# Gated causal convolution block, then forget-gated attention with paged sample decoding

A Trainium2 kernel in Tile, and a series of changes to it. Each change is traced through the code, then its result is given.

The kernel first runs a gated depthwise convolution over 1024 prompt tokens and 8 sample tokens, normalises and gates it into `act`, and projects it in two 512-column halves with `out_tile`, adding the residual and keeping the rows in `x1_scr`. The projections split their operands into a high and a low F32R part, so each projected tile is a sum of partial products gathered in one PSUM bank. The second block projects q, k, v and the gate from the normalised `act` (now called `na`), while the generators in `later_work` (`page_gates`, `keys`, `softmax`, `values` and others), stepped by `pump2`, serve the samples from cache pages fetched through a page table. Prompt attention runs in two passes, `first` and `second`, and a last block applies the output projection. Tile derives all semaphores from the accesses, and tiles of one tag share the slots given by `bufs`.

## The inputs

The reference program's inputs, by name, type and shape:

~~~text
x_prompt: float32 [1, 1024, 1024]
x_sample: float32 [8, 1, 1024]
state_conv: float32 [1, 8, 30, 1024]
cache_k: float32 [80, 128, 16, 64]
cache_v: float32 [80, 128, 16, 64]
cache_logf: float32 [80, 128, 16]
page_table: int32 [8, 8]
a_norm: float32 [1, 1024]
a_w_in: float32 [1, 1024, 3072]
a_conv_w: float32 [1, 31, 1024]
a_conv_b: float32 [1, 1024]
a_ln_g: float32 [1, 1024]
a_ln_b: float32 [1, 1024]
a_w_out: float32 [1, 1024, 1024]
kv_norm: float32 [1024]
kv_w: float32 [1024, 2064]
kv_fb: float32 [16]
k_norm: float32 [64]
b_norm: float32 [1, 1024]
b_w_in: float32 [1, 1024, 2048]
q_norm: float32 [1, 64]
b_w_out: float32 [1, 1024, 1024]
~~~

## The kernel

This version passes the check below. Parts that the changes do not touch are left out, as marked.

~~~python
import math
from contextlib import ExitStack
import concourse.bass as bass
import concourse.tile as tile
from concourse import bass_utils, mybir
from concourse.masks import make_identity
from concourse._compat import with_exitstack
F32 = mybir.dt.float32
F32R = mybir.dt.float32r
BF16 = mybir.dt.bfloat16
I32 = mybir.dt.int32
AF = mybir.ActivationFunctionType
ALU = mybir.AluOpType
AX = mybir.AxisListType
PSUM = bass.MemoryType.PSUM
DRAM = bass.MemoryType.DRAM
P = 128
D = 1024
T = 1024
NS = 8
TA = T + NS
KT = D // P
NH = 16
HD = 64
CW = 31
NPG = 8
EPS = 1e-6
CH = [(0, 264), (264, 384), (648, 384)]
CEARLY = 2
FW = 30 + TA
# ... lines 31 to 37 left out
NPOOL = (NP0, NP1, NP2, NP3, NP4, NP4, NP6, NP7)
CSPLIT = 4
NF = 28
APACE0 = (1, 4, 4)
APACE = (4, 5, 4)
ZPACE = 3
SPAST = 0
NX0 = 1
PSB = 4
PSC = 2
LCH = [(0, 128), (128, 128), (256, 256), (512, 256), (768, 256), (1024, 8)]
EARLY = {(13, 0): "a0", (15, 0): "b0"}
ORDER = "g0 a1 a2 o0 b1 a3 b2 o1 a4 b3 o2 a5 b4 o3 b5 o4 o5"
XNP = (2,)
XPC = 4
XPA = 4
CV0 = 512
XB = 8
XA = 4
WB = 5
NLAG = 1
AVB = 2
KINDS = (0, 0, 1, 1, 2, 2, 3, 3)
QNB = 5
FOLDG = 7
AP0 = 4
AP1 = 4
AP2 = 4
# ... lines 66 to 68 left out
APUMP = (AP0, AP1, AP2, AP3, AP4, AP5)
ZPUMP = 6
VDVE = 4
TLAG = 3
KHB = 6
TNB = 2
QORD = tuple(range(8))
PS_S = 3
PS_O = 1
PTB = 3
PHB = 4
VHB = 2
LAGW = 3
PLO = ((0, 2), (1, 6), (1, 0))
OBANK = 0
DEXP = 1
DLO = 1
EXB = 2
TBB = 1
LEAD = 14
W0E = 2
THR = 2
CHQ = 1
QW = 2
TPOS = 0
QT = 1
QK = 0
QV = 0
QZ = 0
SMF = ()
SMS = ()
PS_Q = 1
MAN = ""
WPRI = 1
WOPRI = 1
START = "w0 n0 t0 w1 n1 n2"
X0V = 1
DLS = 0
DLT = 1
VSP = (0, 4)
PAT = "FSFSFSFFSFSFSF"
def f32(ap):
    return ap.bitcast(F32)
def f32r(ap):
    return ap.bitcast(F32R)
@with_exitstack
def tile_step(ctx, tc, xt, st, stT, vecs, cwT, win, wout, wqkv, wf, wbo, hvec, qgf, ck, cv, cf, pt,
              y_p, y_s, conv_p, conv_s, k_p, v_p, lf_p, k_s, v_s, lf_s):
    nc = tc.nc
    V, S, G, PE, SY = nc.vector, nc.scalar, nc.gpsimd, nc.tensor, nc.sync
    cst = ctx.enter_context(tc.tile_pool(name="cst", bufs=1))
    drm = ctx.enter_context(tc.tile_pool(name="drm", bufs=1, space=DRAM))
    vec = cst.tile([P, KT, 6], F32, name="vec")
    SY.dma_start(out=vec, in_=vecs.rearrange("p (k v) -> p k v", k=KT))
    ident = cst.tile([P, P], F32, name="ident")
    make_identity(nc, ident)
    ones = cst.tile([P, P], F32, name="ones")
    V.memset(ones, 1.0)
    eps_t = cst.tile([P, 1], F32, name="eps_t")
    V.memset(eps_t, EPS)
    def table(name):
        tc.keep_in_program_order(S.preload_act_table_set(name))
    x1_scr = drm.tile([TA, D], F32, name="x1_scr")
    z_scr = drm.tile([KT, P, T], F32, name="z_scr")
    qt_scr = drm.tile([2, D, T], F32, name="qt_scr")
    kt_scr = drm.tile([2, D, T], F32, name="kt_scr")
    c_scr = drm.tile([NH, 10, T], F32, name="c_scr")
    l_scr = drm.tile([NH, 2, 2, 512], F32, name="l_scr")
    qs_scr = drm.tile([NS, D], F32, name="qs_scr")
    hv = cst.tile([P, 2 * HD], F32, name="hv")
    SY.dma_start(out=hv, in_=hvec)
    qg = cst.tile([P, 3], F32, name="qg")
# ... lines 141 to 143 left out
    upper = cst.tile([P, P], F32, name="upper")
    G.affine_select(out=upper, in_=ones, pattern=[[1, P]], compare_op=ALU.is_ge, fill=0.0, base=0, channel_multiplier=-1)
    after = cst.tile([P, P], F32, name="after")
    V.tensor_tensor(out=after, in0=ones, in1=upper, op=ALU.subtract)
    onec = cst.tile([P, 2 * NS - 1], F32, name="onec")
    V.memset(onec, 0.0)
    V.memset(onec[:, NS - 1:NS], 1.0)
    identr = cst.tile([P, P], F32R, name="identr")
    V.tensor_copy(out=identr, in_=ident)
    maskt = cst.tile([P, P], BF16, name="maskt")
    V.memset(maskt, 0.0)
    G.affine_select(out=maskt, in_=maskt, pattern=[[1, P]], compare_op=ALU.is_ge, fill=-1e30, base=0, channel_multiplier=-1)
    identb = cst.tile([P, P], BF16, name="identb")
    make_identity(nc, identb)
    maskb = cst.tile([P, P], BF16, name="maskb")
    V.memset(maskb, 0.0)
    G.affine_select(out=maskb, in_=maskb, pattern=[[-1, P]], compare_op=ALU.is_ge, fill=-1e30, base=0, channel_multiplier=1)
    xs = cst.tile([P, KT, 40], F32R, name="xs")
    V.memset(f32(xs), 0.0)
    def pool_copy(out, in_):
        G.tensor_scalar(out=out, in0=in_, scalar1=1.0, scalar2=1.0, op0=ALU.mult, op1=ALU.mult)
    def token_rstd(v, v2, y, a):
        if v2 is not None:
            V.tensor_tensor(out=v, in0=v, in1=v2, op=ALU.add)
        V.tensor_scalar(out=v, in0=v, scalar1=1.0 / D, scalar2=EPS, op0=ALU.mult, op1=ALU.add)
        S.activation(out=y, in_=v, func=AF.Ln)
        S.activation(out=y, in_=y, func=AF.Exp, scale=-0.5)
        V.scalar_tensor_tensor(out=a, in0=y, scalar=-0.5, in1=y, op0=ALU.mult, op1=ALU.mult)
        V.tensor_tensor(out=a, in0=a, in1=v, op=ALU.mult)
        V.scalar_tensor_tensor(out=v, in0=a, scalar=1.5, in1=y, op0=ALU.add, op1=ALU.mult)
    def rsqrt_small(sp, v, n, pn, out):
        i = sp.tile([P, n], F32, tag="rq", name="rq_i")
        V.tensor_scalar(out=i[:pn].bitcast(I32), in0=v.bitcast(I32), scalar1=1, scalar2=None, op0=ALU.logical_shift_right)
        y = sp.tile([P, n], F32, tag="rq", name="rq_y")
        V.tensor_scalar(out=y[:pn].bitcast(I32), in0=i[:pn].bitcast(I32), scalar1=-1.0, scalar2=float(0x5F3759DF), op0=ALU.mult, op1=ALU.add)
        for it in range(3):
            a = sp.tile([P, n], F32, tag="rq", name="rq_a")
            V.scalar_tensor_tensor(out=a[:pn], in0=y[:pn], scalar=-0.5, in1=y[:pn], op0=ALU.mult, op1=ALU.mult)
            V.tensor_tensor(out=a[:pn], in0=a[:pn], in1=v, op=ALU.mult)
            y2 = out if it == 2 else sp.tile([P, n], F32, tag="rq", name="rq_y")[:pn]
            V.scalar_tensor_tensor(out=y2, in0=a[:pn], scalar=1.5, in1=y[:pn], op0=ALU.add, op1=ALU.mult)
            y = y2
    pN = ctx.enter_context(tc.tile_pool(name="N", bufs=2))
    class Act:
        def __init__(self, name):
            self.h, self.l = [pN.tile([P, KT, TA], F32R, tag="act", name=name + x) for x in "hl"]
        def hi(self, k, o, n):
            return self.h[:, k, o:o + n]
        def lo(self, k, o, n):
            return self.l[:, k, o:o + n]
    def proj(ps, w, act, o, n):
        wh, wl = w
        for k in range(KT):
            ks = slice(k * P, (k + 1) * P)
            PE.matmul(ps[:, :n], wh[:, ks], act.hi(k, o, n), start=(k == 0), stop=False)
            PE.matmul(ps[:, :n], wh[:, ks], act.lo(k, o, n), start=False, stop=False)
            PE.matmul(ps[:, :n], wl[:, ks], act.hi(k, o, n), start=False, stop=(k == KT - 1))
    with ExitStack() as pa:
        pF = pa.enter_context(tc.tile_pool(name="F", bufs=NF))
        sm = pa.enter_context(tc.tile_pool(name="smA", bufs=4))
        pk = pa.enter_context(ExitStack())
        psB = pk.enter_context(tc.tile_pool(name="psB", bufs=PSB, space=PSUM))
        psC = pk.enter_context(tc.tile_pool(name="psC", bufs=PSC, space=PSUM))
        wk = pk.enter_context(tc.tile_pool(name="wkA", bufs=3))
        xb = [XA]
        def half(name):
            return wk.tile([P, 512], F32, tag="x", name=name, bufs=xb[0])
        def ft(name, dt=F32):
            return pF.tile([P, FW], dt, tag="F", name=name)
        def bank(name):
            return psB.tile([P, 512], F32, tag="b", name=name)
        def wload(src, name):
            raw = ft(name + "r")
            SY.dma_start(out=raw[:, :1024], in_=src)
            return raw
        def wcut(raw, name, eng=None):
            wh, wl = ft(name + "h", F32R), ft(name + "l", F32R)
            S.copy(out=wh[:, :1024], in_=raw[:, :1024])
            (eng or V).tensor_tensor(out=wl[:, :1024], in0=raw[:, :1024], in1=f32(wh[:, :1024]), op=ALU.subtract)
            return wh, wl
        def wsplit(src, name):
            return wcut(wload(src, name), name)
        table("natural_log_exp_and_others")
        act = Act("act")
        xts = {}
        def xload(ci):
            o, n = CH[ci]
            xts[ci] = []
            for t0 in range(o, o + n, P):
                tn = min(P, o + n - t0)
                x = ft("x")
                SY.dma_start(out=x[:tn, :D], in_=xt[t0:t0 + tn])
                xts[ci].append((t0 - o, tn, x))
        def xnorm(ci):
            for _, tn, x in xts[ci]:
                sq, v, y = half("sq").bitcast(BF16), sm.tile([P, 1], F32, tag="xv", name="xv"), sm.tile([P, 2], F32, tag="xy", name="xy")
                S.activation(out=sq[:tn, :D], in_=x[:tn, :D], func=AF.Square, accum_out=v[:tn])
                token_rstd(v[:tn], None, y[:tn, 0:1], y[:tn, 1:2])
                (G if ci in XNP else V).tensor_scalar(out=x[:tn, :D], in0=x[:tn, :D], scalar1=v[:tn], scalar2=None, op0=ALU.mult)
        def xturn(ci):
            o, n = CH[ci]
            for k in range(KT):
                if ci == CO[0] and k >= XPC:
                    ps = psC.tile([P, 1024], F32, tag="acc", name="xps")
# ... lines 248 to 257 left out
        CO = [0, 1, 2]
# ... lines 259 to 271 left out
        cw = sm.tile([P, KT, CW], F32, name="cw", bufs=1)
        SY.dma_start(out=cw, in_=cwT.rearrange("p (k j) -> p k j", k=KT))
        cvo = ft("cvo")[:CW - 1 + NS, :D]
        def conv(c, u, lo, hi):
            m, npool = hi - lo, NPOOL[c]
            y = ys[c] = u
            acc = psC.tile([P, 1024], F32, tag="acc", name="acc")[:, :m]
# ... lines 279 to 298 left out
        def stats(ci):
# ... lines 300 to 302 left out
            mv = sm.tile([P, 2, 2], F32, tag="mv", name="mv")
# ... lines 304 to 306 left out
            for ti, (t0, tn) in enumerate(toks):
                s6 = sm.tile([P, 2, 6], F32, tag="s6", name="s6")
# ... lines 309 to 318 left out
            ve = sm.tile([P, 2], F32, tag="ve", name="ve")
            V.tensor_scalar(out=ve[:, :nt], in0=mv[:, :nt, 1], scalar1=EPS, scalar2=None, op0=ALU.add)
            rs = sm.tile([P, 2], F32, tag="lrs", name="lrs")
            rsqrt_small(sm, ve[:, :nt], nt, P, rs[:, :nt])
            nm = sm.tile([P, 2], F32, tag="lnm", name="lnm")
# ... lines 324 to 330 left out
            yield 0
        def swish(ci):
            o, n = LCH[ci]
            for c in range(KT):
                pb = bank("lnb")
                for t0, tn, yn in yns[ci]:
                    PE.transpose(pb[:, t0 - o:t0 - o + tn], yn[c // 4][:tn, c % 4 * P:(c % 4 + 1) * P], ident[:tn, :tn])
                S.activation(out=ys[c][:, o:o + n], in_=pb[:, :n], func=AF.Silu, scale=vec[:, c, 2:3], bias=vec[:, c, 3:4])
                if c % 4 == 3:
                    yield 0
        def gated(ci):
            o, n = LCH[ci]
            for c in range(KT):
                y, z = ys[c][:, o:o + n], zs[c][:, o:o + n]
                V.tensor_tensor(out=z, in0=y, in1=z, op=ALU.mult)
                S.copy(out=act.hi(c, o, n), in_=z)
                (G if c % 2 else V).tensor_tensor(out=act.lo(c, o, n), in0=z, in1=f32(act.hi(c, o, n)), op=ALU.subtract)
            yield 0
# ... lines 349 to 351 left out
        def pump(n):
            n *= T
            lane = 0
            while n > 0 and work:
                lane = 1 - lane if len(work) > 1 and work[1][0] not in (0, work[0][0]) else 0
                try:
                    n -= next(work[lane][1])
                except StopIteration:
                    work.pop(lane)
        rd = sm.tile([P, KT, NS], F32, name="rd", bufs=1)
        def sample_past():
            for hf in range(2):
                t = ft("stt")
                SY.dma_start(out=t[:, :960], in_=stT[:, hf * 960:(hf + 1) * 960])
                for c in range(hf * 4, hf * 4 + 4):
                    pr = wk.tile([P, NS, CW - 1], F32, tag="pr", name="pr", bufs=1)
                    V.tensor_tensor(out=pr, in0=t[:, (c % 4) * 240:(c % 4 + 1) * 240].rearrange("p (s j) -> p s j", s=NS), in1=cw[:, c, 0:CW - 1].unsqueeze(1).broadcast_to([P, NS, CW - 1]), op=ALU.mult)
                    V.tensor_reduce(out=rd[:, c], in_=pr, axis=AX.X, op=ALU.add)
                    V.tensor_scalar(out=rd[:, c], in0=rd[:, c], scalar1=vec[:, c, 1:2], scalar2=None, op0=ALU.add)
        def wrows(hf, k):
            raw = half("wro")
            SY.dma_start(out=raw, in_=wout[k][:, hf * 512:(hf + 1) * 512])
            w = ft("wo", F32R)
            S.copy(out=w[:, 0:512], in_=raw)
            (G if k % 2 else V).tensor_tensor(out=w[:, 512:1024], in0=raw, in1=f32(w[:, 0:512]), op=ALU.subtract)
            return w
        ends = []
        def end_rows():
            c, u = ends.pop()
            pt_ = bank("pt_")
            PE.transpose(pt_[:CW - 1 + NS, :P], u[:, T:FW], ident)
            return S.copy(out=cvo[:, c * P:(c + 1) * P], in_=pt_[:CW - 1 + NS, :P])
        tiles = [(c + KT, c) for c in range(KT)] + [(2 * KT + c,) for c in range(KT)]
        nxt = w0
        for i, cols in enumerate(tiles):
# ... lines 387 to 394 left out
            for oi, ci in enumerate(CO):
                o, n = CH[ci]
                if i < KT:
# ... lines 398 to 406 left out
                    sg = wk.tile([P, 384], F32, tag="w", name="sg", bufs=WB)
# ... lines 408 to 448 left out
        wk = pk.enter_context(tc.tile_pool(name="wkT", bufs=3, reuse_waits="tile"))
        psB = pk.enter_context(tc.tile_pool(name="psT8", bufs=8, space=PSUM, reuse_waits="tile"))
        na = act
        tsum = sm.tile([P, 9], F32, name="tsum", bufs=1)
        V.memset(tsum, 0.0)
        toks = [(t, t * P, min(P, TA - t * P)) for t in range(9)]
        xb[0] = XB
        def out_tile(hf, t, t0, tn, w):
            cs = slice(hf * 512, (hf + 1) * 512)
            ps = bank("po")
            for k in range(KT):
                yh, yl = act.hi(k, t0, tn), act.lo(k, t0, tn)
                PE.matmul(ps[:tn], yh, w[k][:, 0:512], start=(k == 0), stop=False)
                PE.matmul(ps[:tn], yh, w[k][:, 512:1024], start=False, stop=False)
                PE.matmul(ps[:tn], yl, w[k][:, 0:512], start=False, stop=(k == KT - 1))
            x1 = half("x1")
            SY.dma_start(out=x1[:tn], in_=xt[t0:t0 + tn, cs])
            V.tensor_tensor(out=x1[:tn], in0=ps[:tn], in1=x1[:tn], op=ALU.add)
            SY.dma_start(out=x1_scr[t0:t0 + tn, cs], in_=x1[:tn])
            S.activation(out=ps[:tn], in_=x1[:tn], func=AF.Square, accum_out=(tsum if hf == 0 else tsb)[:tn, t:t + 1])
            return x1
        def normed(t, t0, tn, x1b):
            x1a = half("x1a")
            SY.dma_start(out=x1a[:tn], in_=x1_scr[t0:t0 + tn, 0:512])
            v, y, a = [sm.tile([P, 1], F32, tag="tv", name=nm) for nm in ("tv", "ty", "ta")]
            V.tensor_copy(out=v[:tn], in_=tsum[:tn, t:t + 1])
            token_rstd(v[:tn], tsb[:tn, t:t + 1], y[:tn], a[:tn])
            for hf, x in ((0, x1a), (1, x1b)):
                xn = half("xn")
                S.activation(out=xn[:tn], in_=x[:tn], func=AF.Copy, scale=v[:tn])
                ps = bank("pn")
                for q in range(4):
                    PE.transpose(ps[:, q * P:q * P + tn], xn[:tn, q * P:(q + 1) * P], ident[:tn, :tn])
                src = ps.rearrange("p (q t) -> p q t", q=4)[:, :, 0:tn]
                hi, lo = [z[:, hf * 4:hf * 4 + 4, t0:t0 + tn] for z in (act.h, act.l)]
                S.copy(out=hi, in_=src)
                V.tensor_tensor(out=lo, in0=src, in1=f32(hi), op=ALU.subtract)
        for x in ORDER.split():
            ci = int(x[1:])
            if x[0] == "o":
                for t in toks:
                    if LCH[ci][0] <= t[1] < sum(LCH[ci]):
                        out_tile(0, *t, wo)
            else:
                for f in {"a": (stats,), "b": (swish, gated), "g": (gated,)}[x[0]]:
                    for _ in f(ci):
                        pass
        wo = [wrows(1, k) for k in range(KT)]
        table("natural_log_exp_and_others")
        tsb = sm.tile([P, 9], F32, name="tsb", bufs=1)
# ... lines 499 to 503 left out
        for x in prev:
            normed(*x)
    def heads(ap):
        return ap.rearrange("p (h d) -> p h d", d=HD)
    def over_d(ap, pn, nh):
        return ap.unsqueeze(2).broadcast_to([pn, nh, HD])
    def over_h(ap, pn, nh):
        return ap.unsqueeze(1).broadcast_to([pn, nh, HD])
    pD = ctx.enter_context(tc.tile_pool(name="D", bufs=1, reuse_waits="tile"))
    lg = pD.tile([P, 1024], F32, name="lg")
    oT = pD.tile([P, KT, NS], F32, name="oT")
    V.memset(oT, 0.0)
    zS = pD.tile([P, KT, NS], F32, name="zS")
    pti = pD.tile([1, NS * NPG], I32, name="pti")
    SY.dma_start(out=pti, in_=pt.rearrange("(o a) b -> o (a b)", o=1))
    fetched = []
    def fetch(i, *pairs):
        def row():
            return bass.ds(SY.value_load(pti[0:1, i:i + 1], min_val=0, max_val=ck.shape[0] - 1), 1)
        if len(fetched) < 6:
            r = row()
        else:
            with tc.issue_after(fetched[-6].ins):
                r = row()
        for out, src, cs in pairs:
            last = SY.dma_start(out=out, in_=src[r].rearrange("o p c -> (o p) c")[:, cs])
        fetched.append(last)
    later_work = []
    def pump2(n):
        while n > 0 and later_work:
            try:
                next(later_work[0])
                n -= 1
            except StopIteration:
                later_work.pop(0)
    with ExitStack() as pb:
        pW = pb.enter_context(tc.tile_pool(name="W", bufs=1, reuse_waits="tile"))
        wk = pb.enter_context(tc.tile_pool(name="wkB", bufs=2, reuse_waits="tile"))
        sm = pb.enter_context(tc.tile_pool(name="smB", bufs=4, reuse_waits="tile"))
        psB = pb.enter_context(tc.tile_pool(name="psB1", bufs=8, space=PSUM, reuse_waits="tile"))
        def bank(name):
            return psB.tile([P, 512], F32, tag="b", name=name)
        def big(name, dt=F32):
            return pW.tile([P, TA], dt, tag="big", name=name, bufs=3)
        for k in range(KT):
            V.tensor_copy(out=xs[:, k, 0:NS], in_=f32(na.hi(k, T, NS)))
            V.tensor_copy(out=xs[:, k, 32:40], in_=f32(na.lo(k, T, NS)))
        wfr = wk.tile([P, 512], F32, tag="hsq", name="wfr")[:, 0:128].rearrange("p (k h) -> p k h", k=KT)
        SY.dma_start(out=wfr, in_=wf.rearrange("p (k h) -> p k h", k=KT))
        wfs = sm.tile([P, KT, 48], F32R, name="wfs", bufs=1)
        V.memset(f32(wfs), 0.0)
        for k in range(KT):
            S.activation(out=wfs[:, k, 0:NH], in_=wfr[:, k], func=AF.Copy, scale=vec[:, k, 4:5])
            V.scalar_tensor_tensor(out=wfs[:, k, 32:48], in0=wfr[:, k], scalar=vec[:, k, 4:5], in1=f32(wfs[:, k, 0:NH]), op0=ALU.mult, op1=ALU.subtract)
        lf = sm.tile([P, 9, NH], F32, name="lf", bufs=1)
        def gates():
            lfx = big("lfx")
            yield
            for o, n in CH:
                ps = bank("pf")
                for k in range(KT):
                    PE.matmul(ps[0:48, :n], wfs[:, k], na.hi(k, o, n), start=(k == 0), stop=False)
                    PE.matmul(ps[0:48, :n], wfs[:, k], na.lo(k, o, n), start=False, stop=(k == KT - 1))
                t = wk.tile([NH, 384], F32, tag="hsq", name="lft")
                S.copy(out=t[:, :n], in_=ps[32:48, :n])
                V.scalar_tensor_tensor(out=lfx[0:NH, o:o + n], in0=ps[0:NH, :n], scalar=qg[0:NH, 1:2], in1=t[:, :n], op0=ALU.add, op1=ALU.add)
                yield
            pl = bank("pl")
            for i in range(9):
                tn = min(P, TA - i * P)
                PE.transpose(pl[:tn, i * NH:(i + 1) * NH], lfx[0:NH, i * P:i * P + tn], ident[:NH, :NH])
            yield
            lw = big("lgw")
            x, e, d, sv, s2 = [lw[:, i * 144:(i + 1) * 144].rearrange("p (a b) -> p a b", a=9) for i in range(5)]
# ... lines 578 to 621 left out
        def wpieces(src, gain, eng=SY):
            ws = []
            for k in range(KT):
                raw = pW.tile([P, 512], F32, tag="wraw", name="wraw", bufs=3)
                eng.dma_start(out=raw, in_=src[k])
                w = pW.tile([P, 1024], F32R, tag="wp", name="wp", bufs=15)
                S.activation(out=w[:, 0:512], in_=raw, func=AF.Copy, scale=vec[:, k, gain:gain + 1])
                V.scalar_tensor_tensor(out=w[:, 512:1024], in0=raw, scalar=vec[:, k, gain:gain + 1], in1=f32(w[:, 0:512]), op0=ALU.mult, op1=ALU.subtract)
                ws.append(w)
            return ws
        rows_s = [qs_scr, k_s.rearrange("s o h d -> s (o h d)"), v_s.rearrange("s o h d -> s (o h d)")]
        def sample_rows(kind):
            t = big("qkv"[kind] + "s")[0:NS, 0:D]
            SY.dma_start(out=t, in_=rows_s[kind])
            return t
        def head_rstd(src, pn, nh, out):
            n = nh * HD
            sq = wk.tile([P, 512], F32, tag="hsq", name="hsq")
            v = sm.tile([P, 8], F32, tag="hv", name="hvv")
            y = sm.tile([P, 8], F32, tag="hv", name="hvy")
            a = sm.tile([P, 8], F32, tag="hv", name="hva")
# ... lines 643 to 651 left out
        def token_tile(kind, half, t, ps):
            cs = slice(half * 512, (half + 1) * 512)
            if kind == 2:
                vo = wk.tile([P, 512], F32, tag="qn", name="vo", bufs=QNB)
# ... lines 656 to 658 left out
            qn = wk.tile([P, 512], F32, tag="qn", name="qn", bufs=QNB)
            S.copy(out=qn, in_=ps)
            r = sm.tile([P, 8], F32, tag="hr", name="hr")
# ... lines 662 to 664 left out
            if kind:
                kn = wk.tile([P, 512], F32, tag="kn", name="kn", bufs=1)
# ... lines 667 to 670 left out
        def turned():
            dst, gain, half, t, qn = turn.pop(0)
            ps = bank("ptq")
            for q in range(4):
                PE.transpose(ps[:, q * P:(q + 1) * P], qn[:, q * P:(q + 1) * P], ident)
            hi, lo = [wk.tile([P, 512], F32R, tag="tn", name=nm, bufs=TNB) for nm in ("tnh", "tnl")]
            S.activation(out=hi, in_=ps, func=AF.Copy, scale=gain)
            V.scalar_tensor_tensor(out=lo, in0=ps, scalar=gain, in1=f32(hi), op0=ALU.mult, op1=ALU.subtract)
            for i, x in ((0, hi), (1, lo)):
                (S if QT > i else SY).dma_start(out=dst[i].rearrange("(q p) t -> p q t", p=P)[:, half * 4:half * 4 + 4, t * P:(t + 1) * P], in_=f32(x).rearrange("p (q t) -> p q t", q=4))
        def sample(kind, half, ws):
            cs = slice(half * 512, (half + 1) * 512)
            ps = bank("pss")
            for k in range(KT):
                PE.matmul(ps[0:40], xs[:, k], ws[k][:, 0:512], start=(k == 0), stop=False)
                PE.matmul(ps[0:40], xs[:, k], ws[k][:, 512:1024], start=False, stop=(k == KT - 1))
            t = wk.tile([NS, 512], F32, tag="qn", name="st", bufs=QNB)
            S.copy(out=t, in_=ps[32:40])
            src = wk.tile([NS, 512], F32, tag="qn", name="sr", bufs=QNB)
            V.tensor_tensor(out=src, in0=ps[0:NS], in1=t, op=ALU.add)
            if kind < 2:
                r = sm.tile([P, 8], F32, tag="hr", name="hrs")
                head_rstd(src, NS, 8, r[:NS])
                V.tensor_tensor(out=heads(src), in0=heads(src), in1=over_d(r[:NS], NS, 8), op=ALU.mult)
                g = hv[:NS, HD:] if kind == 0 else hv[:NS, 0:HD]
                V.tensor_tensor(out=heads(src), in0=heads(src), in1=over_h(g, NS, 8), op=ALU.mult)
            SY.dma_start(out=rows_s[kind][:, cs], in_=src)
        def keys(half):
            cs = slice(half * 512, (half + 1) * 512)
            for s_ in range(NS):
                qb = pW.tile([P, 512], F32, tag="qb", name="qb", bufs=2)
                SY.dma_start(out=qb, in_=qs_scr[s_:s_ + 1, cs].broadcast_to([P, 512]))
                for g in range(NPG):
                    i = s_ * NPG + g
                    kt = pW.tile([P, 512], F32, tag="kh", name="kh", bufs=KHB)
                    fetch(i, (kt, ck, cs))
                    (V if g % 4 == 3 else G).tensor_tensor(out=kt, in0=kt, in1=qb, op=ALU.mult)
                    V.tensor_reduce(out=lg[:, i * NH + half * 8:i * NH + half * 8 + 8], in_=heads(kt), axis=AX.X, op=ALU.add)
                    yield
        fl = pW.tile([P, 1024], F32, name="fl")
        def page_gates():
            npool = cf.shape[0]
            cp = [big("cp") for _ in range(2)]
            for x in range(2):
                SY.dma_start(out=cp[x][:npool, 0:1024], in_=cf.rearrange("n p h -> n (p h)")[:, x * 1024:(x + 1) * 1024])
            ptf = sm.tile([1, NS * NPG], F32, name="ptf", bufs=1)
            V.tensor_copy(out=ptf, in_=pti)
            pg = bank("pgt")
            PE.matmul(pg[:, 0:NS * NPG], ones[0:1, :], ptf, start=True, stop=True)
            PE.matmul(pg[:, 64:65], upper, ones[:, 0:1], start=True, stop=True)
            num = sm.tile([P, 1], F32, name="num", bufs=1)
            V.tensor_scalar(out=num, in0=pg[:, 64:65], scalar1=-1.0, scalar2=None, op0=ALU.add)
            oh = sm.tile([P, NS * NPG], F32, name="oh", bufs=1)
            V.tensor_scalar(out=oh, in0=pg[:, 0:NS * NPG], scalar1=num, scalar2=None, op0=ALU.is_equal)
            yield
            fl3 = fl.rearrange("p (i h) -> p h i", h=NH)
            for q in range(2):
                ps = bank("pgl")
                for h in range(8):
                    for x in range(2):
                        PE.matmul(ps[x * 64:x * 64 + 64, h * 64:h * 64 + 64], cp[x][:, 0:1024].rearrange("p (r h) -> p r h", h=NH)[:npool, :, q * 8 + h], oh[:npool], start=True, stop=True)
                S.copy(out=fl3[:, q * 8:q * 8 + 8], in_=ps.rearrange("p (h i) -> p h i", h=8))
                yield
        bias = [None]
        def page_bias():
            yield from [None] * 4
            fl4 = fl[:, 0:1024].rearrange("p (s g h) -> p s g h", s=NS, g=NPG)
            later = big("later")
            la4 = later[:, 0:1024].rearrange("p (s g h) -> p s g h", s=NS, g=NPG)
            V.memset(la4[:, :, NPG - 1], 0.0)
            for g in range(NPG - 2, -1, -1):
                V.tensor_tensor(out=la4[:, :, g], in0=la4[:, :, g + 1], in1=fl4[:, :, g + 1], op=ALU.add)
            dl = big("dl")
            V.tensor_tensor(out=dl[0:NS, 0:1024].rearrange("p (s g h) -> p s g h", s=NS, g=NPG),
                            in0=lf[:NS, 8].unsqueeze(1).unsqueeze(1).broadcast_to([NS, NS, NPG, NH]),
                            in1=ident[:NS, :NS].unsqueeze(2).unsqueeze(3).broadcast_to([NS, NS, NPG, NH]), op=ALU.mult)
            b = bias[0] = big("bias")
            for hf in range(2):
                yield from [None] * 4
                cs = slice(hf * 512, (hf + 1) * 512)
                pb_ = bank("pb")
                PE.matmul(pb_, after, fl[:, cs], start=True, stop=False)
                PE.matmul(pb_, ones, later[:, cs], start=False, stop=False)
                PE.matmul(pb_, ones[0:NS, :], dl[0:NS, cs], start=False, stop=True)
                S.copy(out=b[:, cs], in_=pb_)
        def spread(src, name):
            dm = sm.tile([NS, NS, NH], F32, tag="dm", name="dm" + name, bufs=2)
            V.tensor_tensor(out=dm, in0=src.unsqueeze(1).broadcast_to([NS, NS, NH]), in1=ident[:NS, :NS].unsqueeze(2).broadcast_to([NS, NS, NH]), op=ALU.mult)
            return dm.rearrange("p s h -> p (s h)")
        def softmax():
            V.tensor_tensor(out=lg, in0=lg, in1=bias[0][:, 0:1024], op=ALU.add)
            qk, ks = sample_rows(0), sample_rows(1)
            ln = sm.tile([NS, NH], F32, name="lnew", bufs=1)
# ... lines 764 to 766 left out
            m1 = sm.tile([P, NS], F32, name="m1", bufs=1)
# ... lines 768 to 775 left out
            mx = sm.tile([NS, NH], F32, name="mx", bufs=1)
# ... lines 777 to 781 left out
            yield from [None] * 2
            pm = bank("pm3")
            PE.matmul(pm[:, 0:P], ones[0:NS, :], mm, start=True, stop=True)
            mb = sm.tile([P, P], F32, tag="mb", name="mb", bufs=2)
            V.tensor_copy(out=mb, in_=pm[:, 0:P])
            lg4 = lg.rearrange("p (s g h) -> p s g h", s=NS, g=NPG)
            def over_g(ap):
                return ap.rearrange("p (s h) -> p s h", s=NS).unsqueeze(2).broadcast_to([P, NS, NPG, NH])
            V.tensor_tensor(out=lg4, in0=lg4, in1=over_g(mb), op=ALU.subtract)
            S.activation(out=lg, in_=lg, func=AF.Exp)
            rp = sm.tile([P, P], F32, name="rp", bufs=1)
            V.tensor_reduce(out=rp.rearrange("p (s h) -> p s h", s=NS), in_=lg.rearrange("p (s g h) -> p s h g", s=NS, g=NPG), axis=AX.X, op=ALU.add)
            ld_ = spread(ln, "d")
            yield from [None] * 4
            pd = bank("pd")
            PE.matmul(pd[:, 0:P], ones, rp, start=True, stop=False)
            PE.matmul(pd[:, 0:P], ones[0:NS, :], ld_, start=False, stop=True)
            rb = sm.tile([P, P], F32, tag="mb", name="rb", bufs=2)
            V.reciprocal(out=rb, in_=pd[:, 0:P])
            V.tensor_tensor(out=lg4, in0=lg4, in1=over_g(rb), op=ALU.mult)
            pi = bank("pi")
            PE.matmul(pi[:NS, 0:NH], onec[:, NS - 1:2 * NS - 1], rp[:, 0:NH], start=True, stop=False)
            for s_ in range(1, NS):
                PE.matmul(pi[:NS, 0:NH], onec[:, NS - 1 - s_:2 * NS - 1 - s_], rp[:, s_ * NH:(s_ + 1) * NH], start=False, stop=s_ == NS - 1)
            den = sm.tile([NS, NH], F32, name="den", bufs=1)
            V.tensor_tensor(out=den, in0=pi[:NS, 0:NH], in1=ln, op=ALU.add)
            V.reciprocal(out=den, in_=den)
            V.tensor_tensor(out=ln, in0=ln, in1=den, op=ALU.mult)
            lns.append(ln)
        lns = []
        def new_row():
            yield from [None] * 2
            ln = lns[0]
            nv = sample_rows(2)
            V.tensor_tensor(out=heads(nv), in0=heads(nv), in1=over_d(ln, NS, NH), op=ALU.mult)
            yield from [None] * 4
            pot = bank("pot")
            for k in range(KT):
                PE.transpose(pot[:, k * NS:(k + 1) * NS], nv[:, k * P:(k + 1) * P], ident[:NS, :NS])
            V.tensor_tensor(out=oT, in0=oT, in1=pot[:, 0:KT * NS].rearrange("p (k s) -> p k s", k=KT), op=ALU.add)
        def values():
            def fold_(s_, av):
                pv = bank("pv")
                for k in range(KT):
                    PE.matmul(pv[:, k:k + 1], av[:, k * P:(k + 1) * P], ones[:, 0:1], start=True, stop=True)
                V.tensor_tensor(out=oT[:, :, s_], in0=pv[:, 0:KT], in1=oT[:, :, s_], op=ALU.add)
            prev = []
            for s_ in range(NS):
                av = pW.tile([P, D], F32, tag="av", name="av", bufs=AVB)
                for g in range(NPG):
                    i = s_ * NPG + g
                    vt = [pW.tile([P, 512], F32, tag="kh", name="vt", bufs=KHB) for _ in range(2)]
                    fetch(i, *[(vt[x], cv, slice(x * 512, x * 512 + 512)) for x in range(2)])
                    for x in range(2):
                        ax = av[:, x * 512:x * 512 + 512]
                        p0 = i * NH + x * 8
                        V.tensor_tensor(out=heads(vt[x] if g else ax), in0=heads(vt[x]), in1=over_d(lg[:, p0:p0 + 8], P, 8), op=ALU.mult)
                        if g:
                            (V if g % VDVE == 3 else G).tensor_tensor(out=ax, in0=ax, in1=vt[x], op=ALU.add)
                    if g == FOLDG and len(prev) >= AVB - 1:
                        fold_(*prev.pop(0))
                    yield
                prev.append((s_, av))
            for x in prev:
                fold_(*x)
        table("natural_log_exp_and_others")
        def gate(half, ws):
            for j in range(4):
                f = half * 4 + j
                for o, n in ((0, 512), (512, 256), (768, 264)):
                    pz = bank("pz")
                    for k in range(KT):
                        PE.matmul(pz[:, :n], ws[k][:, j * P:(j + 1) * P], na.hi(k, o, n), start=(k == 0), stop=False)
                        PE.matmul(pz[:, :n], ws[k][:, j * P:(j + 1) * P], na.lo(k, o, n), start=False, stop=False)
                        PE.matmul(pz[:, :n], ws[k][:, 512 + j * P:512 + (j + 1) * P], na.hi(k, o, n), start=False, stop=(k == KT - 1))
                    m = min(n, T - o)
                    zt = wk.tile([P, 512], F32, tag="qn", name="zt", bufs=QNB)
                    S.activation(out=zt[:, :m], in_=pz[:, :m], func=AF.Silu)
                    (S if QZ else SY).dma_start(out=z_scr[f][:, o:o + m], in_=zt[:, :m])
                    if turn:
                        turned()
                    if o + n > T:
                        S.activation(out=zS[:, f], in_=pz[:, m:n], func=AF.Silu)
                pump2(ZPUMP)
            if half:
                pump2(1000)
# ... lines 868 to 907 left out
    with ExitStack() as pat:
        ld = pat.enter_context(tc.tile_pool(name="ld", bufs=2, reuse_waits="tile"))
        hd = pat.enter_context(tc.tile_pool(name="hd", bufs=3, reuse_waits="tile"))
        wk = pat.enter_context(tc.tile_pool(name="wkC", bufs=2, reuse_waits="tile"))
        sm = pat.enter_context(tc.tile_pool(name="smC", bufs=4, reuse_waits="tile"))
        psS = pat.enter_context(tc.tile_pool(name="psS", bufs=PS_S, space=PSUM, reuse_waits="tile"))
        psO = pat.enter_context(tc.tile_pool(name="psO", bufs=PS_O, space=PSUM, reuse_waits="tile"))
        psQ = pat.enter_context(tc.tile_pool(name="psQ", bufs=PS_Q, space=PSUM, reuse_waits="tile"))
        def qbank(name):
            if OBANK:
                return psO.tile([P, 512], F32, tag="o", name=name)
            return psQ.tile([P, 512], F32, tag="q", name=name)
        vf = v_p[0].rearrange("t h d -> t (h d)").rearrange("(i p) f -> p i f", p=P)
        vps, szs, ogs = {}, {}, {}
        def load(h):
            q1, q2, k1, k2 = [hd.tile([P, 1024], F32R, tag=nm, name=nm) for nm in ("q1", "q2", "k1", "k2")]
            vh = hd.tile([P, 8, P], F32R, tag="vh", name="vh", bufs=VHB)
# ... lines 925 to 934 left out
            if e == 0:
                vp = vps[hp] = ld.tile([P, 8, P], F32, tag="vp", name="vp")
                SY.dma_start(out=vp, in_=vf[:, :, hp * P:(hp + 1) * P])
                sz = szs[hp] = ld.tile([P, T], F32, tag="sz", name="sz")
                SY.dma_start(out=sz, in_=z_scr[hp])
            return q1, q2, k1, k2, vh
        def values_split(h, vh, x):
            hp, e = divmod(h, 2)
            ve = vps[hp][:, x:x + 4, e * HD:(e + 1) * HD]
            pool_copy(vh[:, x:x + 4, 0:HD], ve)
            G.tensor_tensor(out=vh[:, x:x + 4, HD:], in0=ve, in1=f32(vh[:, x:x + 4, 0:HD]), op=ALU.subtract)
        off_ = []
        def put_off(n, f):
            off_.append([n, f])
        def catch_up(n=1):
            for x in list(off_):
                x[0] -= n
                if x[0] < 0:
                    off_.remove(x)
                    x[1]()
        def first(h, q1, q2, k1, k2, vh):
            nm = sm.tile([P, 8], F32, tag="nm", name="nm")
            sr = sm.tile([P, 8], F32, tag="sr", name="sr")
            for qi in QORD:
                nk = (qi + 1) * P
                qsl = slice(qi * P, (qi + 1) * P)
                ss = qbank("ss") if nk in SMF else psS.tile([P, 1024], F32, tag="s", name="ss")
# ... lines 962 to 969 left out
                def expsum(ss=ss, nk=nk, qi=qi):
                    ex = wk.tile([P, 1024], BF16, tag="ex", name="ex", bufs=EXB)
                    S.activation(out=ex[:, :nk], in_=ss[:, :nk], func=AF.Exp, bias=nm[:, qi:qi + 1], accum_out=sr[:, qi:qi + 1])
# ... lines 973 to 979 left out
        def logsum(h, c, nm, sr, q2):
# ... lines 981 to 983 left out
            lc = sm.tile([P, 8], F32R, tag="lc", name="lc")
            V.tensor_copy(out=lc[:, 0:4], in_=nm[:, cs])
            V.tensor_tensor(out=lc[:, 4:8], in0=nm[:, cs], in1=f32(lc[:, 0:4]), op=ALU.subtract)
            def turn():
                ps = qbank("lt")
                PE.transpose(f32r(ps[0:8, 0:P]), lc, identr)
                lt = sm.tile([8, P], F32, tag="lt", name="lt")
                S.copy(out=lt, in_=ps[0:8, 0:P])
                SY.dma_start(out=l_scr[h, c].rearrange("a (t q) -> (a t) q", t=4), in_=lt)
                SY.dma_start(out=f32(q2[HD + 4:HD + 6, c * 512:(c + 1) * 512]), in_=l_scr[h, c])
            put_off(DLT, turn)
        def second(h, q1, q2, k1, k2, vh):
            hp, e = divmod(h, 2)
            if e == 0:
                ogs[hp] = wk.tile([P, T], F32, tag="og", name="og", bufs=1)
            og = ogs[hp]
            queue = []
            def weigh(c, po, pieces, ph, pl):
# ... lines 1002 to 1006 left out
                if pieces[-1][0] == 4 * c + 3:
                    tb = wk.tile([HD, 512], F32, tag="tb", name="tb", bufs=TBB)
                    S.copy(out=tb, in_=po[HD:P])
                    V.tensor_tensor(out=og[e * HD:(e + 1) * HD, c * 512:(c + 1) * 512], in0=po[0:HD], in1=tb, op=ALU.add)
            for c in range(2):
                po = psO.tile([P, 512], F32, tag="o", name="po")
                for j0 in range(0, 4 * c + 4, 2):
# ... lines 1014 to 1018 left out
                    st = qbank("st") if off in SMS else psS.tile([P, 1024], F32, tag="s", name="st")
# ... lines 1020 to 1026 left out
                    pt_, ph, pl = [wk.tile([P, 1024], dt, tag=nm, name=nm, bufs=b) for nm, dt, b in (("pt", F32, PTB), ("ph", F32R, PHB), ("pl", F32R, PHB))]
                    S.activation(out=pt_[:, :off], in_=st[:, :off], func=AF.Exp)
                    pool_copy(ph[:, :off], pt_[:, :off])
                    def low(off=off, pt_=pt_, ph=ph, pl=pl, plo=(c, j0) in PLO):
                        (G if plo else V).tensor_tensor(out=pl[:, :off], in0=pt_[:, :off], in1=f32(ph[:, :off]), op=ALU.subtract)
# ... lines 1032 to 1049 left out
        def firsts():
            for h in range(NH):
                yield from first(h, *hs[h])
        def seconds():
            for h in range(NH):
                if h + 2 < NH:
                    hs.append(load(h + 2))
                yield from second(h, *hs[h])
# ... lines 1058 to 1068 left out
    with ExitStack() as po_:
        wk = po_.enter_context(tc.tile_pool(name="wkD", bufs=2, reuse_waits="tile"))
        psD = po_.enter_context(tc.tile_pool(name="psD", bufs=8, space=PSUM, reuse_waits="tile"))
        def dbank(name):
            return psD.tile([P, 512], F32, tag="b", name=name)
        V.tensor_tensor(out=oT, in0=oT, in1=zS, op=ALU.mult)
        os_ = wk.tile([P, KT, 40], F32R, name="os_", bufs=1)
# ... lines 1076 to 1079 left out
        def wrows(hf, k):
            raw = wk.tile([P, 512], F32, tag="wr", name="wbr", bufs=4)
            SY.dma_start(out=raw, in_=wbo[k][:, hf * 512:(hf + 1) * 512])
            w = wk.tile([P, 1024], F32R, tag="wb", name="wb", bufs=16)
            S.copy(out=w[:, 0:512], in_=raw)
            G.tensor_tensor(out=w[:, 512:1024], in0=raw, in1=f32(w[:, 0:512]), op=ALU.subtract)
            return w
        def resid(hf, t0, tn):
            x = wk.tile([P, 512], F32, tag="xr", name="xr", bufs=10)
            SY.dma_start(out=x[:tn], in_=x1_scr[t0:t0 + tn, hf * 512:(hf + 1) * 512])
            return x
        def part(ps, w, k, t):
            ts = slice(t * P, (t + 1) * P)
            PE.matmul(ps, oa.hi(k, t * P, P), w[:, 0:512], start=(k == 0), stop=False)
            PE.matmul(ps, oa.hi(k, t * P, P), w[:, 512:1024], start=False, stop=False)
            PE.matmul(ps, oa.lo(k, t * P, P), w[:, 0:512], start=False, stop=(k == KT - 1))
        def finish(hf, t, ps, x):
            V.tensor_tensor(out=x, in0=ps, in1=x, op=ALU.add)
            SY.dma_start(out=y_p[0, t * P:(t + 1) * P, hf * 512:(hf + 1) * 512], in_=x)
        def sample_out(hf, ws):
            x = resid(hf, T, NS)
            ps = dbank("pys")
            for k in range(KT):
                PE.matmul(ps[0:40], os_[:, k], ws[k][:, 0:512], start=(k == 0), stop=False)
                PE.matmul(ps[0:40], os_[:, k], ws[k][:, 512:1024], start=False, stop=(k == KT - 1))
            V.tensor_tensor(out=x[:NS], in0=ps[32:40], in1=x[:NS], op=ALU.add)
            V.tensor_tensor(out=x[:NS], in0=ps[0:NS], in1=x[:NS], op=ALU.add)
            SY.dma_start(out=ysv[:, hf * 512:(hf + 1) * 512], in_=x[:NS])
# ... lines 1108 to 1125 left out
_OUTS = [((1, 1024, 1024), 'float32'), ((8, 1, 1024), 'float32'), ((1, 1, 30, 1024), 'float32'),
         ((1, 8, 30, 1024), 'float32'), ((1, 1024, 16, 64), 'float32'), ((1, 1024, 16, 64), 'float32'),
         ((1, 1024, 16), 'float32'), ((8, 1, 16, 64), 'float32'), ((8, 1, 16, 64), 'float32'), ((8, 1, 16), 'float32')]
def kernel(**inputs):
# ... lines 1130 to 1134 left out
    def fold(m):
        return m.reshape(KT, P, -1).transpose(1, 0, 2)
# ... lines 1137 to 1141 left out
    def cols(w):
        n = w.shape[1] // P
        return c_(w.reshape(KT, P, n, P).transpose(2, 1, 0, 3).reshape(n, P, KT * P))
# ... lines 1145 to 1152 left out
    qgf = c_(np.stack([np.tile(g['q_norm'][0], 2), np.tile(g['kv_fb'], P // NH), np.tile(g['k_norm'], 2)], axis=1))
# ... lines 1154 to 1158 left out
    args = [nc.dram_tensor(k, a.shape, mybir.dt.from_np(a.dtype), kind="ExternalInput").ap() for k, a in arrays.items()]
    for i, (shape, dt) in enumerate(_OUTS):
        args.append(nc.dram_tensor(f"out_{i}_dram", shape, mybir.dt.from_np(np.dtype(dt)), kind="ExternalOutput").ap())
# ... lines 1162 to 1166 left out
~~~

## The check

Each version is built for the chip and then run in the instruction-level simulator with its race detector on. The run must end, and the outputs must be finite and agree with the reference within bounds. A version can fail by a data race (a PSUM bank conflict among them), a semaphore race, a deadlock, NaN or inf, wrong values, a read of memory that it has not written, or a refusal by the build. The simulator fills memory that was never written with NaN and refuses most reads of bytes that still belong to an earlier tile. Tile gives a tile its slot at its first write; tiles of one tag take their slots in the order in which the code first writes them, while other ready work may be reordered; a deadlock over slots is found when the kernel is built.

## Change 1, to the kernel above

~~~diff
--- before.py
+++ after.py
@@ -61,8 +61,8 @@
 QNB = 5
 FOLDG = 7
 AP0 = 4
-AP1 = 4
-AP2 = 4
+AP1 = 3
+AP2 = 5
 AP3 = 5
 AP4 = 4
 AP5 = 2
@@ -160,6 +160,9 @@
     G.affine_select(out=maskb, in_=maskb, pattern=[[-1, P]], compare_op=ALU.is_ge, fill=-1e30, base=0, channel_multiplier=1)
     xs = cst.tile([P, KT, 40], F32R, name="xs")
     V.memset(f32(xs), 0.0)
+    def samples(act):
+        V.tensor_copy(out=xs[:, :, 0:NS], in_=f32(act.h[:, :, T:TA]))
+        V.tensor_copy(out=xs[:, :, 32:40], in_=f32(act.l[:, :, T:TA]))
     def pool_copy(out, in_):
         G.tensor_scalar(out=out, in0=in_, scalar1=1.0, scalar2=1.0, op0=ALU.mult, op1=ALU.mult)
     def token_rstd(v, v2, y, a):
@@ -456,13 +459,19 @@
         def out_tile(hf, t, t0, tn, w):
             cs = slice(hf * 512, (hf + 1) * 512)
             ps = bank("po")
-            for k in range(KT):
-                yh, yl = act.hi(k, t0, tn), act.lo(k, t0, tn)
-                PE.matmul(ps[:tn], yh, w[k][:, 0:512], start=(k == 0), stop=False)
-                PE.matmul(ps[:tn], yh, w[k][:, 512:1024], start=False, stop=False)
-                PE.matmul(ps[:tn], yl, w[k][:, 0:512], start=False, stop=(k == KT - 1))
             x1 = half("x1")
             SY.dma_start(out=x1[:tn], in_=xt[t0:t0 + tn, cs])
+            if tn == NS:
+                for k in range(KT):
+                    PE.matmul(ps[0:40], xs[:, k], w[k][:, 0:512], start=(k == 0), stop=False)
+                    PE.matmul(ps[0:40], xs[:, k], w[k][:, 512:1024], start=False, stop=(k == KT - 1))
+                V.tensor_tensor(out=x1[:tn], in0=ps[32:40], in1=x1[:tn], op=ALU.add)
+            else:
+                for k in range(KT):
+                    yh, yl = act.hi(k, t0, tn), act.lo(k, t0, tn)
+                    PE.matmul(ps[:tn], yh, w[k][:, 0:512], start=(k == 0), stop=False)
+                    PE.matmul(ps[:tn], yh, w[k][:, 512:1024], start=False, stop=False)
+                    PE.matmul(ps[:tn], yl, w[k][:, 0:512], start=False, stop=(k == KT - 1))
             V.tensor_tensor(out=x1[:tn], in0=ps[:tn], in1=x1[:tn], op=ALU.add)
             SY.dma_start(out=x1_scr[t0:t0 + tn, cs], in_=x1[:tn])
             S.activation(out=ps[:tn], in_=x1[:tn], func=AF.Square, accum_out=(tsum if hf == 0 else tsb)[:tn, t:t + 1])
~~~

The change sets `AP1` to 3 and `AP2` to 5, defines a helper `samples`, and has `out_tile` compute the last token tile from `xs` with rows 0 to 7 and 32 to 39 added. Two things are to be checked: whether the new pacing leaves every `later_work` generator finished before its results are read, and whether `xs` holds the sample columns of `act` when `out_tile` reads it.

`AP1` and `AP2` are two entries of `APUMP`, and they sum to 8 before and after. In `gate`, `if half:` leads to `pump2(1000)`, against 2 x 64 steps of `keys` and 64 of `values`, and `pump2` pops each exhausted generator. The last block reads `oT` after that. `later_work` is itself created after the block that holds `out_tile`, so the pacing cannot alter what `out_tile` computes.

`toks` ends with (8, 1024, 8), so `tn == NS` sends that tile to the product over `xs[:, k]` in both halves. `xs` is written by `V.memset(f32(xs), 0.0)` at setup, and by `V.tensor_copy(out=xs[:, k, 0:NS], in_=f32(na.hi(k, T, NS)))` and its twin after the block has closed. The diff defines `samples`, a new name, and adds no call of it.

So all 40 columns are zero when the matmuls read them. Rows 0 to 7 and 32 to 39 of `ps` are zero, and `x1` stays the bare `xt` row. `x1_scr` then carries sample rows without the convolution branch, which reach `y_s`, `k_s`, `v_s` and `lf_s` as finite wrong values.

Verdict: it gives wrong values.

Result: the version gave wrong values.

~~~text
output 0 (1, 1024, 1024): relative error 8.006e-06 (under 2e-2 is asked for); farthest at (0, 979, 263): -10.061613082885742 for -10.063419342041016
output 1 (8, 1, 1024): relative error 1.278e+00 (under 2e-2 is asked for); farthest at (5, 0, 628): -41.4552116394043 for 32.90168762207031
output 2 (1, 1, 30, 1024): relative error 7.158e-07 (under 2e-2 is asked for); farthest at (0, 0, 15, 208): -9.365954399108887 for -9.365938186645508
output 3 (1, 8, 30, 1024): relative error 1.735e-07 (under 2e-2 is asked for); farthest at (0, 0, 29, 570): 2.573747396469116 for 2.5737392902374268
output 4 (1, 1024, 16, 64): relative error 1.401e-06 (under 2e-2 is asked for); farthest at (0, 778, 7, 4): -3.5452702045440674 for -3.545292854309082
[cut]
~~~

## Change 2, to the kernel above

~~~diff
--- before.py
+++ after.py
@@ -720,7 +720,7 @@
             PE.matmul(pg[:, 64:65], upper, ones[:, 0:1], start=True, stop=True)
             num = sm.tile([P, 1], F32, name="num", bufs=1)
             V.tensor_scalar(out=num, in0=pg[:, 64:65], scalar1=-1.0, scalar2=None, op0=ALU.add)
-            oh = sm.tile([P, NS * NPG], F32, name="oh", bufs=1)
+            oh = sm.tile([P, P], F32, tag="mb", name="oh", bufs=2)[:, 0:NS * NPG]
             V.tensor_scalar(out=oh, in0=pg[:, 0:NS * NPG], scalar1=num, scalar2=None, op0=ALU.is_equal)
             yield
             fl3 = fl.rearrange("p (i h) -> p h i", h=NH)
~~~

The change takes `oh` in `page_gates` from the two-slot tag `mb`, as a slice of a wider tile, in place of a buffer of its own. Two things are to be checked: whether the `pgl` matmuls, the last readers of `oh`, come before any write that needs its slot, and whether the tiles of tag `mb` in `softmax` can each get one of the two slots.

`oh` is written once, by the `ALU.is_equal` line, and read by 2 x 8 x 2 = 32 matmuls into the two `pgl` banks, all inside `page_gates`. Those matmuls also need `cp` and a bank, and no other tile of tag `mb`. They read `oh[:npool]`, whose 64 columns are exactly the ones written. `softmax` adds `bias[0]`, which `page_bias` sets from `fl`, and `page_gates` fills `fl`. The matmuls therefore stand in the code ahead of the writes to `mb` and `rb`, and Tile keeps the slot until the 32nd has read it.

A slot is [P, P], 512 bytes per partition, as `mb` and `rb` already need. If `oh` still holds one slot, `mb` takes the other. The last reader of `mb` is the subtraction on `lg4`; `rb` comes from `pd`, which needs `rp`, which needs the `AF.Exp` after that subtraction. `mb` is thus finished before the data of `rb` exists, so `rb` has a slot even if `oh` is late. The slot of `oh` comes back without waiting for either of them.

Verdict: it passes the check.

Result: the version passed the check.

## Change 3, to the kernel above

~~~diff
--- before.py
+++ after.py
@@ -70,7 +70,7 @@
 ZPUMP = 6
 VDVE = 4
 TLAG = 3
-KHB = 6
+KHB = 5
 TNB = 2
 QORD = tuple(range(8))
 PS_S = 3
~~~

The change lowers `KHB` from 6 to 5, so the `kt` tiles of `keys` and the `vt` pairs of `values` share five slots of tag `kh`. Two things are to be checked: whether every `kh` tile can get a slot without waiting on work ordered behind it, and whether the order that `fetch` sets with `fetched[-6]` is consistent with the waits for five slots.

In `keys` one step writes `kt` by `fetch`, multiplies it in place, reduces it into `lg` and only then yields. In `values` one step writes the pair `vt`, multiplies both, adds both into `ax` (for `g` of 0 the product goes straight to `ax`), and then yields. No reader of a `kh` tile stands behind its own yield, so in code order at most two tiles of the tag are live. First writes follow code order. Whenever everything ahead of a `kh` write has been done, all five slots are free for a first tile and four for a second. No tile waits on work ordered behind it.

From the seventh call on, `fetch` places its row load behind `fetched[-6].ins`, the last DMA of six calls earlier. In `keys` that is tile n-6, while the slot wait for tile n reaches back to the readers of an earlier tile of the tag. In `values` six calls are twelve tiles, and the slot wait still reaches back to an earlier tile. Both edges lead from earlier code to later code, so they cannot form a circle.

Verdict: it passes the check.

Result: the version passed the check.
